# A change to a kernel

A Trainium2 kernel in raw Bass. Each change is traced through the code before it is run; then its result is given, and at the end why.

## The inputs

From the reference program:

~~~python
D_MODEL = 1024
BATCH = 1
SEQ = 256
DEPTH = 2
HEAD_DIM = 64
ROT_DIM = HEAD_DIM // 4
ROPE_THETA = 500000.0
NORM_EPS = 1e-6
NEG_INF = -1e30
MOBA_HEADS = 8
MOBA_BLOCK = 256
MOBA_TOPK = 3
MOBA_Q_CHUNK = 32
NSA_HEADS = 8
NSA_KV_HEADS = 2
NSA_GROUP = NSA_HEADS // NSA_KV_HEADS
NSA_CMP_LEN = 32
NSA_CMP_STRIDE = 16
NSA_CMP_HIDDEN = 256
NSA_SEL_BLOCK = 64
NSA_SEL_TOPK = 16
NSA_WINDOW = 512
NSA_Q_CHUNK = 32
NSA_FORCE = 1e4
DIFF_HEADS = 8
DIFF_QK_DIM = HEAD_DIM
DIFF_V_DIM = 2 * HEAD_DIM
DIFF_Q_CHUNK = 128
FFN_HIDDEN = -(-8 * D_MODEL // (3 * 256)) * 256
MOBA_W = MOBA_HEADS * HEAD_DIM
NSA_Q_W = NSA_HEADS * HEAD_DIM
NSA_KV_W = 3 * 2 * NSA_KV_HEADS * HEAD_DIM
NSA_GATE_W = 3 * NSA_HEADS
SPARSE_IN = 3 * MOBA_W + NSA_Q_W + NSA_KV_W + NSA_GATE_W
SPARSE_SPLITS = [MOBA_W, 2 * MOBA_W, 3 * MOBA_W, 3 * MOBA_W + NSA_Q_W, 3 * MOBA_W + NSA_Q_W + NSA_KV_W]
SPARSE_OUT = MOBA_W + NSA_Q_W
DIFF_OUT = DIFF_HEADS * DIFF_V_DIM
DEPTH_2 = 1
GRID_W = 64
EPS = 1e-6
def setup_inputs(seed=0):
    out = dict(first_inputs(seed))
    for name, value in second_inputs(seed + 1).items():
        if name != "x":
            out[name + "_2"] = value
    return out
def setup_inputs(seed=0):
    import zlib
    import numpy as np
    out = dict(_drawn_inputs(seed))
    spreads = {}
    factors = {'attn_norm': 3.66,
     'moba_q_norm': 8.0,
     'moba_k_norm': 8.0,
     'nsa_q_norm': 8.0,
     'nsa_k_norm': 8.0,
     'nsa_cmp_pos': 6.029,
     'diff_q_norm': 7.973,
     'diff_k_norm': 8.0,
     'diff_out_norm': 4.986,
     'ctx_2': 2.796,
     'c_ctx_2': 4.506,
     'ada_b_2': 3.192,
     'norm_g_2': 5.607,
     'dn_norm_g_2': 8.0,
     'final_g_2': 2.799}
    for name, (base, spread) in spreads.items():
        noise = np.random.default_rng([zlib.crc32(name.encode()), seed]).standard_normal(out[name].shape)
        drawn = base * np.exp(spread * noise) if base else spread * noise
        out[name] = jnp.asarray(drawn.astype(out[name].dtype))
    for name, factor in factors.items():
        out[name] = (out[name] * factor).astype(out[name].dtype)
    return out
~~~

## The kernel

This version passes the check below. Parts that the changes do not touch are left out, as marked.

~~~python
import math
from contextlib import ExitStack
import concourse.bass as bass
import numpy as np
from concourse import mybir
ALU = mybir.AluOpType
ACT = mybir.ActivationFunctionType
AX = mybir.AxisListType
F32 = mybir.dt.float32
F32R = mybir.dt.float32r
I32 = mybir.dt.int32
U32 = mybir.dt.uint32
P = 128
D = 1024
# ... lines 15 to 22 left out
HEAD = 64
ROT = HEAD // 4
HALF = ROT // 2
# ... lines 26 to 32 left out
Z_MQ, Z_MK, Z_MV, Z_NQ, Z_KV, Z_GATE = 0, 512, 1024, 1536, 2048, 2816
KV_BRANCH, KV_VALUE = 256, 128
DIFF_LAM_INIT = 0.8 - 0.6 * float(np.exp(-0.3 * 1))
DN_HEADS = 8
# ... lines 37 to 68 left out
        self.of, self.at = of, 0
# ... lines 70 to 98 left out
class Modulation:
    def __init__(self, nc, k, st, weights, vectors, first, last, slots=None):
# ... lines 101 to 115 left out
        for part, _ in self.parts():
            pool.memset(part, 0.0).then_inc(self.zeroed, 1)
    def load_bias(self, sp):
        for n, (part, bias) in enumerate(self.parts()):
            sp.wait_ge(self.zeroed, n + 1)
            sp.dma_start(part[1:2, :], bias.unsqueeze(0)).then_inc(self.bias_loaded, 16)
    def load(self, sp, chunk):
        at = chunk - self.first
# ... lines 124 to 127 left out
        to = self.slots[at % len(self.slots)].rearrange("p (j n) -> p j n", n=WIDE)
        sp.dma_start(to, row_chunk(self.weights, chunk)).then_inc(self.w_loaded[at % len(self.slots)], 16)
    def fold(self, dve, chunk):
        at = chunk - self.first
# ... lines 132 to 166 left out
        to = self.slot(j)[:, 0:self.sources[j].shape[-1]]
# ... lines 168 to 190 left out
def opening(nc, k, ins, weights, gain, bias_row, feed):
    with Stage(nc, "open") as st:
# ... lines 193 to 196 left out
        turns = st.sb("turns", [P, TT, HALF])
# ... lines 198 to 209 left out
        c_ready, product, summed, squared, mean_ready, root_ready, h_ready, turned, hi_ready, copied = (
            st.sem(n) for n in ("c_ready", "product", "summed", "squared", "mean_ready", "root_ready", "h_ready",
# ... lines 212 to 220 left out
        block = st.block()
# ... lines 222 to 274 left out
        def _(pe):
# ... lines 276 to 281 left out
            pe.transpose(psum[:, 0, 0:6 * KT], gain_rows[:], k["ident"][0:6 * KT, 0:6 * KT]).then_inc(columns_turned, 1)
# ... lines 283 to 301 left out
        def _(dve):
            step = InOrder(dve, dve_done)
            dve.wait_ge(tables, 1)
            dve.tensor_copy(cb[:], silu_c.unsqueeze(2).broadcast_to([P, KT, P])).then_inc(c_ready, 1)
# ... lines 306 to 325 left out
            dve.tensor_copy(turns[:], rest[:, 0]).then_inc(reduced, 1)
            dve.wait_ge(squared, TT)
# ... lines 328 to 349 left out
            def low(n):
                dve.wait_ge(hi_ready, n + 1)
                dve.tensor_tensor(target(k["h_lo"], n), turned_tile(n), target(k["h_hi"], n).bitcast(F32),
                                  ALU.subtract).then_inc(copied, 1)
# ... lines 354 to 364 left out
        def _(act):
            act.dma_start(bias_row[0:1, 0:AW], bias[0:AW].unsqueeze(0)).then_inc(b_loaded, 16)
# ... lines 367 to 379 left out
            for t in range(TT):
                act.activation(h[:, t, :], x[:, t, :], ACT.Square, accum_out=ss[:, t:t + 1]).then_inc(squared, 1)
# ... lines 382 to 402 left out
class TurnedNorm:
# ... lines 404 to 407 left out
        self.half = st.sb(f"{name}_half", [P, TT])
# ... lines 409 to 415 left out
    def turn(self, pe, c):
        if c >= 4:
            pe.wait_ge(self.filled, c - 3)
        for t in range(TT):
            if c == 0:
                pe.wait_ge(self.diag_ready, t + 1)
            last = pe.matmul(self.bank(c)[:, t * P:(t + 1) * P], self.x[:, t, c * P:(c + 1) * P], self.diag[:, t, :],
                             start=True, stop=True)
        last.then_inc(self.turned, 1)
# ... lines 425 to 438 left out
    def halves(self, pool):
# ... lines 440 to 444 left out
    def factors(self, dve):
        dve.wait_ge(self.root_ready, 1)
        for t in range(TT):
            dve.tensor_scalar(self.diag[:, t, :], self.k["ident"][:], self.ss[:, t:t + 1], None, ALU.mult).then_inc(self.diag_ready, 1)
# ... lines 449 to 454 left out
def turn(nc, k, name, z, blocks, out_t, transfers=()):
    with Stage(nc, name) as st:
        banks = 6
        psum = st.ps("psum", [P, banks, CW])
        turned, copied = st.sem("turned"), st.sem("copied")
        moved = st.sem("moved")
        pairs = [blocks[i:i + 2] for i in range(0, len(blocks), 2)]
        block = st.block()
        @block.sync
        def _(sp):
            for to, of, arrived in transfers:
                sp.dma_start(to, of).then_inc(arrived, 16)
        def bank_free(pe, n):
            if n >= banks:
                prior = n - banks
                pe.wait_ge(copied if prior % 2 == 0 else moved, prior // 2 + 1)
# ... lines 471 to 475 left out
        def _(pe):
            for n, pair in enumerate(pairs):
                bank_free(pe, n)
                for b, col in enumerate(pair):
                    for t in range(TT):
                        last = pe.transpose(psum[:, n % banks, b * S + t * P:b * S + (t + 1) * P],
                                            z[:, t, col:col + P], k["ident"][:])
                last.then_inc(turned, 1)
        @block.vector
        def _(dve):
            for n in range(0, len(pairs), 2):
                dve.wait_ge(turned, n + 1)
                dve.tensor_copy(*source(n)).then_inc(copied, 1)
        @block.scalar
        def _(act):
            for n in range(1, len(pairs), 2):
                act.wait_ge(turned, n + 1)
                act.copy(*source(n)).then_inc(moved, 1)
def project(nc, k, name, h_t, chunks, feed, residual=None, out=None, ada=None, row=None, feeds=(), ahead=None):
    with Stage(nc, name) as st:
        beside = Modulation(nc, k, st, *ada) if ada else None
        sums = Sums(nc, k, st, row[0], row[1], 2) if row else None
        columns = Columns(st, k, "ahead", *ahead, k["cols"]) if ahead else None
        pcols = st.ps("pcols", [P, 2 * KT]) if ahead else None
        halves = list(range(ada[2], ada[3])) if ada else []
# ... lines 501 to 508 left out
        block = st.block()
# ... lines 510 to 527 left out
        def _(sp):
            for j in range(len(chunks)):
                if j >= ring:
                    sp.wait_ge(w_split, PIECES + j - ring)
                    feed.load(sp, j)
                for n in halves_at(j, len(chunks)):
                    beside.load(sp, halves[n])
                if j == 0 and ada:
                    beside.load_bias(sp)
            for feed_ahead in feeds:
                feed_ahead.begin(sp)
        if ada:
            @block.gpsimd
            def _(pool):
                beside.zero(pool)
        @block.tensor
        def _(pe):
# ... lines 545 to 567 left out
            if columns:
                pe.wait_ge(beside.folded, len(halves))
                columns.make(pe, pcols, (0,))
        @block.vector
        def _(dve):
            low_w(dve, 0)
            if sums:
                dve.wait_ge(sums.moved, len(sums.jobs))
# ... lines 576 to 618 left out
def project_heads(nc, k, name, chunks, groups, feed, z, ada, fold_slots, transfers=(), norm=None):
    with Stage(nc, name) as st:
# ... lines 621 to 624 left out
        for _, _, _, gain in groups:
            if not any(gain is g for g in known):
                known.append(gain)
        heads = [n // span for _, span, n, _ in groups for _ in range(span)]
        ends, at = {}, -1
# ... lines 630 to 632 left out
        most, final = max(heads), len(heads) - 1
# ... lines 634 to 649 left out
        gains_loaded, squared, summed, mean_ready, root_ready, factor_ready, rotated = (st.sem(n) for n in (
            "gains_loaded", "squared", "summed", "mean_ready", "root_ready", "factor_ready", "rotated"))
        jobs = [(j, t) for j in range(len(chunks)) for t in range(TT)]
        block = st.block()
# ... lines 654 to 683 left out
        def _(pool):
            if norm:
                norm.halves(pool)
                norm.roots(pool)
                pool.wait_ge(norm.split, KT)
            beside.zero(pool)
# ... lines 690 to 722 left out
        def _(dve):
# ... lines 724 to 731 left out
            def mean(j):
                n = heads[j]
                dve.wait_ge(squared, j + 1)
# ... lines 735 to 795 left out
        def _(act):
# ... lines 797 to 802 left out
            def square(j):
# ... lines 804 to 807 left out
                act.activation(sq[:, :, 0:width], in_banks(j)[:, :, 0:width], ACT.Square).then_inc(squared, 1)
# ... lines 809 to 848 left out
def compress(nc, k, z, q_t, pc_t, vc, gates, small, w1, w1_loaded, w2, w2_loaded, ada):
    G = 2
    N = G * NCMP
    with Stage(nc, "cmp") as st:
# ... lines 853 to 855 left out
        (silu_c, row, _), = ada[1]
# ... lines 857 to 882 left out
        block = st.block()
        @block.sync
        def _(sp):
            for n, chunk in enumerate(folded + summed):
                if n >= 2 + len(folded):
                    sp.wait_ge(row_summed, n - 1 - len(folded))
                elif n >= 2:
                    sp.wait_ge(beside.folded, n - 1)
                beside.fetch(sp, n, chunk)
                if n == 1:
                    beside.load_bias(sp)
        @block.gpsimd
        def _(pool):
            pool.memset(warm[:], 0.0).then_inc(warm_ready, 1)
            beside.zero(pool)
# ... lines 898 to 981 left out
        def _(dve):
# ... lines 983 to 985 left out
            step(dve.tensor_reduce(stack[:], k["ident"][:].rearrange("p (j n) -> p n j", n=GROUP), AX.X, ALU.add))
# ... lines 987 to 1019 left out
            dve.tensor_tensor(sc[:], sc[:], mx[:].unsqueeze(3).broadcast_to(wide), ALU.subtract).then_inc(shifted, 1)
# ... lines 1021 to 1025 left out
            dve.tensor_tensor(sc[:], sc[:], sm[:].unsqueeze(3).broadcast_to(wide), ALU.mult).then_inc(p_ready, 1)
# ... lines 1027 to 1030 left out
def sparse_attention(nc, k, z, zt, pc_t, vc, gates, o_t, feeds):
# ... lines 1032 to 1038 left out
    with Stage(nc, "attn") as st:
# ... lines 1040 to 1050 left out
        block = st.block()
        parts = ((0, P), (P, SC))
        halves = (slice(0, HEAD), slice(HEAD, P))
        ends = [u for u, pair in enumerate(pairs) if pair[5] != "first"]
        @block.sync
        def _(sp):
            for feed in feeds:
                feed.begin(sp)
# ... lines 1059 to 1164 left out
def experts(nc, k, name, feeds, halved, hid_done, kept, table, g, ins, out):
# ... lines 1166 to 1169 left out
    with Stage(nc, name) as st:
# ... lines 1171 to 1175 left out
        py = st.ps("py", [P, TT * 2, CW])
        finished, warm_set, warmed, g_loaded, squared, mean_ready, root_ready, inverted, ready, written = (
            st.sem(n) for n in ("finished", "warm_set", "warmed", "g_loaded", "squared", "mean_ready", "root_ready",
# ... lines 1179 to 1184 left out
        block = st.block()
# ... lines 1186 to 1228 left out
        def _(pool):
            pool.memset(warm[:], 1.0).then_inc(warm_set, 1)
        @block.scalar
        def _(act):
# ... lines 1233 to 1248 left out
            for t in range(TT):
                act.wait_ge(summed, t + 1)
                act.activation(tmp[t], x[:, t, :], ACT.Square, accum_out=ss[:, t:t + 1]).then_inc(squared, 1)
# ... lines 1252 to 1254 left out
        def _(dve):
# ... lines 1256 to 1290 left out
            def mean(t):
                dve.wait_ge(squared, t + 1)
# ... lines 1293 to 1310 left out
def sparse_layer(nc, k, ins, mod, next_mod, gain, ring, feed_up, feeds):
    x = k["x"]
    c = k["silu_c"][:, 0, :]
    with Stage(nc, "l0") as st:
        m = [mod[:, i * D:(i + 1) * D] for i in range(6)]
        with Stage(nc, "l0a") as sa:
# ... lines 1317 to 1319 left out
            with Stage(nc, "l0b") as sb:
# ... lines 1321 to 1346 left out
                blocks = [Z_MQ + i * P for i in range(4)] + [Z_MK + i * P for i in range(4)]
# ... lines 1348 to 1373 left out
def swiglu(nc, name, k, feeds, h_split, x, ahead, gate, ada, row, feeds_ahead):
# ... lines 1375 to 1379 left out
    with Stage(nc, name) as st:
        sums = Sums(nc, k, st, row, (10, 11), 2) if row is not None else None
# ... lines 1382 to 1387 left out
        py = st.ps("py", [P, TT * 2, CW])
# ... lines 1389 to 1401 left out
        block = st.block()
        step = 2 * D // PIECES
# ... lines 1404 to 1410 left out
        def _(sp):
            feed_v.begin(sp)
            for i in range(tiles):
                if i >= ring:
                    split(sp, i - ring)
                    feed_u.load(sp, i)
                    sp.wait_ge(v_split, i - ring + 1)
                    feed_v.load(sp, i)
                if 2 <= i < chunks + 2:
                    beside.load(sp, first + i - 2)
                if i == 1:
                    beside.load_bias(sp)
            for n in range(ring):
                split(sp, tiles - ring + n)
                for feed in feeds_ahead:
                    feed.load(sp, n)
        @block.gpsimd
        def _(pool):
            norm.halves(pool)
            norm.roots(pool)
            pool.wait_ge(norm.split, KT)
            beside.zero(pool)
# ... lines 1433 to 1528 left out
        def _(dve):
# ... lines 1530 to 1573 left out
            if sums:
                dve.wait_ge(sums.moved, len(sums.jobs))
# ... lines 1576 to 1594 left out
        block = st.block()
        if made:
            @block.tensor
            def _(pe):
                made.sum(pe)
                columns.make(pe, pcols)
# ... lines 1601 to 1603 left out
        def _(sp):
            sp.dma_start(g[:], gain.partition_broadcast(P)).then_inc(loaded, 16)
            for feed in feeds:
                feed.begin(sp)
        @block.scalar
        def _(act):
            if gate is not None:
                act.activation(gate, gate, ACT.Silu).then_inc(gated, 1)
            act.wait_ge(mean_ready, 1)
            act.activation(ss[:], ss[:], ACT.Sqrt).then_inc(root_ready, 1)
            if made:
                made.move(act)
# ... lines 1616 to 1634 left out
def diff_attention(nc, k, ins, z, zt, row, gate, weights, feeds, ahead):
# ... lines 1636 to 1638 left out
    with Stage(nc, "diff") as st:
# ... lines 1640 to 1643 left out
        half = st.sb("half", [P, TT])
# ... lines 1645 to 1670 left out
        block = st.block()
        @block.sync
        def _(sp):
            sp.dma_start(lp[:].rearrange("p a d -> p (a d)"), ins["diff_lambda"].partition_broadcast(P)
                         ).then_inc(loaded, 16)
            sp.dma_start(g[:], ins["diff_out_norm"].unsqueeze(1)).then_inc(g_loaded, 16)
            for h in range(HEADS):
                if h >= ring:
                    sp.wait_ge(w_split, h - ring + 1)
                sp.dma_start(w[:, h % ring].rearrange("p (j n) -> p j n", n=WIDE),
                             weights[:, :, h * WIDE:(h + 1) * WIDE].rearrange("j p n -> p j n")
                             ).then_inc(w_loaded[h % ring], 16)
            for feed in feeds:
                feed.begin(sp)
# ... lines 1685 to 1770 left out
        def _(dve):
# ... lines 1772 to 1807 left out
            def mean(h):
                s = ss[:, h % 2, :]
                dve.wait_ge(squared, h + 1)
# ... lines 1811 to 1835 left out
        def _(act):
# ... lines 1837 to 1853 left out
            def square(h):
# ... lines 1855 to 1860 left out
                last.then_inc(squared, 1)
# ... lines 1862 to 1909 left out
TILES = 2 * TT
def delta_qkv(nc, k, ins, h_t, q_t, k_t, v_t, v_tok, feed, columns_c):
    with Stage(nc, "dnqkv") as st:
# ... lines 1913 to 1931 left out
        blocks = 3 * KT
        block = st.block()
        @block.sync
        def _(sp):
            sp.dma_start(ctx[:], ins["ctx"].rearrange("(t p) d -> p t d", p=P)).then_inc(ctx_loaded, 16)
            sp.dma_start(taps[:], ins["dn_conv"]).then_inc(taps_loaded, 16)
            for b in range(ring, blocks):
                if b == ring:
                    sp.wait_ge(w_split_first, 1)
                else:
                    sp.wait_ge(w_split, b - ring)
                feed.load(sp, b)
        @block.gpsimd
        def _(pool):
            norm.halves(pool)
            norm_c.halves(pool)
            norm.roots(pool)
            pool.wait_ge(norm.diag_ready, TT)
            for b in range(1, blocks):
                if b == 2:
                    norm_c.roots(pool)
                pool.wait_ge(w_hi_ready, b + 1)
                pool.tensor_tensor(w_lo[:, b % 2, :], feed.slot(b), w_hi[:, b % 2, :].bitcast(F32), ALU.subtract
                                   ).then_inc(w_split, 1)
# ... lines 1956 to 2054 left out
def delta_gates(nc, k, ins, h_t, q_t, k_tok, dg, small, chunks, feed, out, spare):
# ... lines 2056 to 2060 left out
    with Stage(nc, "dngate") as st:
# ... lines 2062 to 2090 left out
        turns = [(t, v) for t in range(TILES) for v in range(3 if t < TT else 2)]
        square_q = spare.rearrange("p (h s) -> p h s", h=DN_HEADS)
        jobs = [(j, t) for j in range(len(chunks)) for t in range(TT)]
        ring = feed.ring
        block = st.block()
# ... lines 2096 to 2100 left out
        def _(sp):
            for j in range(ring, len(chunks)):
                sp.wait_ge(w_split, PIECES + j - ring)
                feed.load(sp, j)
        @block.gpsimd
        def _(pool):
            pool.memset(eps[:, 0:1], EPS).then_inc(made, 1)
            pool.memset(eps[:, 1:2], EPS * P).then_inc(made, 1)
            for n in range(2 * TILES):
                of = k_tok[:, n // 2, n % 2 * CW:(n % 2 + 1) * CW]
                if n >= 2:
                    pool.wait_ge(k_summed, n - 1)
                pool.tensor_tensor(square_k[:, n % 2], of, of, ALU.mult).then_inc(k_squared, 1)
        @block.tensor
        def _(pe):
# ... lines 2116 to 2145 left out
            for t in range(TT):
                for h in range(DN_HEADS):
                    at = t * DN_HEADS + h
# ... lines 2149 to 2154 left out
            for d in range(2):
                heads = slice(d * DN_HEADS, (d + 1) * DN_HEADS)
                pe.matmul(pg.rearrange("p (t n) -> p t n", t=TILES)[:, :, heads], k["incl"][:, d, :], a[:, :, heads],
                          start=True, stop=True)
            pe.wait_ge(norm_logged, 1)
            pe.matmul(pl[:, 0:TILES * DH], k["ones"][:], a[:].rearrange("p t n -> p (t n)"), start=True,
                      stop=True).then_inc(sums, 1)
# ... lines 2162 to 2164 left out
            for n, (t, v) in enumerate(turns):
                last = pe.transpose(pr[:, n // 4, n % 4 * P:(n % 4 + 1) * P],
                                    parts[:, t, v].rearrange("p a n -> p (a n)").bitcast(F32), k["ident"][:])
# ... lines 2168 to 2171 left out
        def _(act):
# ... lines 2173 to 2198 left out
            act.activation(log_q[:].rearrange("p t h -> p (t h)"), pq[:, 0:TT * DN_HEADS], ACT.Ln, bias=eps[:, 1:2],
# ... lines 2200 to 2202 left out
            act.copy(zero[:], k["ident"][:, 0:1]).then_inc(zeroed, 1)
            act.wait_ge(zeroed, 1)
            act.activation(parts[:].rearrange("p t v a n -> p (t v a n)"), zero[:].broadcast_to([P, TILES * 3 * P]),
# ... lines 2206 to 2223 left out
        def _(dve):
# ... lines 2225 to 2244 left out
            dve.tensor_reduce(stack[:], k["ident"][:].rearrange("p (j n) -> p n j", n=2 * DH), AX.X, ALU.add
# ... lines 2246 to 2251 left out
            step(dve.tensor_tensor(a[:], ba[:, :, DH:2 * DH], dt[:].unsqueeze(1).broadcast_to(wide), ALU.add))
# ... lines 2253 to 2269 left out
            dve.scalar_tensor_tensor(a[:], a[:], -1.0, la[:].unsqueeze(1).broadcast_to(wide), ALU.mult,
# ... lines 2271 to 2273 left out
            for d in range(2):
                heads = slice(d * DN_HEADS, (d + 1) * DN_HEADS)
                step(dve.tensor_scalar(len_k[:, :, heads], sum_k[:], -0.5, None, ALU.mult))
                step(dve.tensor_scalar(len_q[:, :, heads], log_q[:], -0.5, None, ALU.mult))
            step(dve.tensor_tensor(low_b[:], low_b[:], len_k[:], ALU.add))
            take(0)
            dve.wait_ge(sums, 1)
# ... lines 2281 to 2298 left out
            for v, n in ((0, 4), (1, 4), (2, len(turns) - 8)):
                step(dve.tensor_copy(rows[:, 4 * v:4 * v + n, :], pr[:, v, 0:n * P].rearrange("p (n s) -> p n s", n=n)))
            take(6)
def delta_matrices(nc, k, dg, q_t, k_t, at_m, qd, ada, spare):
    units = [(pair, h) for pair in range(TILES // 2) for h in range(0, DN_HEADS, 2)]
# ... lines 2304 to 2306 left out
    with Stage(nc, "dnmat") as st:
# ... lines 2308 to 2311 left out
        eye = st.sb("eye", [P, P], F32R)
# ... lines 2313 to 2321 left out
        block = st.block()
# ... lines 2323 to 2325 left out
        def _(sp):
            for chunk in range(ada[2], ada[3]):
                beside.load(sp, chunk)
        @block.tensor
        def _(pe):
# ... lines 2331 to 2347 left out
            for j, (u, d, kind) in enumerate(jobs):
# ... lines 2349 to 2356 left out
                head = d * DN_HEADS + h0
                pe.matmul(bank, eye[:], masks[:, kind, d, :].unsqueeze(1).broadcast_to([P, 4, P]), start=True,
                          stop=False)
                for m, t in enumerate(tiles):
                    pe.matmul(four[:, :, m, :], rows[:, row_of(t, 0), :], minus[:, head:head + 2, :], start=False, stop=False)
                for n in range(2):
                    last = pe.matmul(bank[:, n * S:(n + 1) * S], sel[:, head + n, :],
# ... lines 2364 to 2366 left out
        def _(dve):
            dve.tensor_tensor(pick[:], k["ident"][:, 0:DH], k["ident"][:, DH:2 * DH], ALU.add).then_inc(sel_made, 1)
            dve.wait_ge(sel_made, 1)
            dve.tensor_copy(sel[:], pick[:].unsqueeze(2).broadcast_to([P, DH, P])).then_inc(sel_ready, 1)
            for j, (u, d, kind) in enumerate(jobs):
                pair, h0 = units[u]
                grid = (pgram if kind else pkq)[:, u % 2, :].rearrange("p (h t s) -> p h t s", h=2, t=2)
                to = (at_m if kind else qd)[:, 2 * pair:2 * pair + 2, d, h0:h0 + 2, :].rearrange("p t h s -> p h t s")
                dve.wait_ge(grams, u + 1)
                dve.wait_ge(decays, j + 1)
                dve.tensor_tensor(to, grid, dt[:, j % RING], ALU.mult).then_inc(used, 1)
                if j in fold_after:
                    beside.fold(dve, fold_after[j])
        @block.scalar
        def _(act):
            act.copy(eye[:], k["ident"][:]).then_inc(mask_ready, 1)
            act.copy(masks[:, 0], k["decay_mask"][:]).then_inc(mask_ready, 1)
            act.copy(masks[:, 1], k["strict"][:]).then_inc(mask_ready, 1)
            act.wait_ge(sel_made, 1)
            act.activation(minus[:], pick[:].unsqueeze(2).broadcast_to([P, DH, P]), ACT.Copy, scale=-1.0
                           ).then_inc(sel_ready, 1)
            for j in range(len(jobs)):
                act.wait_ge(summed, j + 1)
                if j >= RING:
                    act.wait_ge(used, j - RING + 1)
                act.activation(dt[:, j % RING].rearrange("p h t s -> p (h t s)"), pexp[:, j % BANKS, :], ACT.Exp
                               ).then_inc(decays, 1)
def delta_inverse(nc, k, at_m):
    levels = 5
    BLK = P // 2
    phases = ["turn"] + list(range(levels + 1)) + ["off", "merge"]
    lag = 4
    ticks = []
    for n in range(len(phases) * TILES + lag):
        for d in range(2):
            at = n - lag * d
            if 0 <= at < len(phases) * TILES:
                ticks.append((d, at // len(phases), phases[at % len(phases)]))
    with Stage(nc, "dninv") as st:
        eye = st.sb("eye", [P, BLK])
        y_full = st.sb("y_full", [P, 2, DN_HEADS, P])
        xy = st.sb("xy", [P, 2, DN_HEADS, 2, BLK])
        yi = st.sb("yi", [P, 2, 2, DN_HEADS, BLK])
        s = st.sb("s", [P, 2, DN_HEADS, BLK])
# ... lines 2411 to 2443 stand in the diff
                        x, y = xy[src, d, head, 0, :], xy[src, d, head, 1, :]
                    if step < levels - 1:
                        pe.matmul(out[dst, head, 0, :], y, x, start=True, stop=True)
# ... lines 2447 to 2472 stand in the diff
                        last = pe.matmul(pxy[own, d, 1, cols], y_full[other, d, h, own], m[other, h, other],
# ... lines 2474 to 2481 stand in the diff
                    last.then_inc(merged[d], 1)
                else:
                    if phase < levels:
                        square(d, g, phase)
                    if phase:
                        apply(d, g, phase)
        @block.scalar
        def _(act):
            for d, g, phase in ticks:
                m = at_m[:, g, d]
# ... lines 2492 to 2548 stand in the diff
    n_jobs = len(jobs)
    FIRST, LAST = 4, n_jobs - 4
    with Stage(nc, "dnrec") as st:
        state = st.sb("state", [P, 2, 2, 4, P])
        rhs = st.sb("rhs", [P, 2, 4, P])
        kd = st.sb("kd", [P, 2, 4, P])
        vn = st.sb("vn", [P, 2, 4, P])
        bv = st.sb("bv", [P, 2, 4, P])
        faded = st.sb("faded", [P, 2, 4, P])
        tmp = st.sb("tmp", [P, 2, 4, P])
        pks = st.ps("pks", [P, 2, CW])
        pqs = st.ps("pqs", [P, CW])
        pvn = st.ps("pvn", [P, CW])
        psu = st.ps("psu", [P, 2, CW])
        poi = st.ps("poi", [P, 2, CW])
        recalled, bv_ready, rhs_ready, q_ready, kd_ready, v_new, vn_ready, updated, decayed, \
            state_ready, out_made, out_done, dve_done = (st.sem(n) for n in (
                "recalled", "bv_ready", "rhs_ready", "q_ready", "kd_ready", "v_new", "vn_ready",
                "updated", "decayed", "state_ready", "out_made", "out_done", "dve_done"))
        block = st.block()
        def four(ap):
            return ap.rearrange("p (h s) -> p h s", h=4)
        def factor(what, i):
            t, d, g = jobs[i]
            v = dg[what][:, t, d * DN_HEADS + g * 4:d * DN_HEADS + g * 4 + 4]
            return v.unsqueeze(2).broadcast_to([P, 4, P])
        def outs(i):
            return sum(1 for t, _, _ in jobs[:i] if t < TT)
        @block.tensor
        def _(pe):
            def recall(i):
# ... lines 2580 to 2634 left out
        def _(pool):
            for i, (t, d, g) in enumerate(jobs[:LAST]):
                if i >= 2:
                    pool.wait_ge(updated, i - 1)
                pool.tensor_tensor(kd[:, i % 2], k_tok[:, t, g * 4 * P:(g + 1) * 4 * P].rearrange(
                    "p (h s) -> p h s", h=4), factor("exp_rest", i), ALU.mult).then_inc(kd_ready, 1)
                if i < FIRST:
                    continue
                pool.wait_ge(state_ready, i - 1 if i >= FIRST + 2 else i - 3)
                pool.tensor_tensor(faded[:, i % 2], state[:, d, g], factor("exp_last", i), ALU.mult
                                   ).then_inc(decayed, 1)
        @block.scalar
        def _(act):
            def weighed(i):
# ... lines 2649 to 2651 left out
                elif i >= FIRST + 2:
                    act.wait_ge(rhs_ready, i - 5)
                for h in range(4):
                    n = d * DN_HEADS + g * 4 + h
# ... lines 2656 to 2658 left out
            def recalled_q(i):
# ... lines 2660 to 2665 left out
                for h in range(4):
                    n = d * DN_HEADS + g * 4 + h
# ... lines 2668 to 2685 left out
        def _(dve):
# ... lines 2687 to 2696 left out
            def finish(i):
# ... lines 2698 to 2702 left out
                elif i < LAST:
# ... lines 2704 to 2723 left out
def turn_back(nc, k, name, pairs, feeds, transfers=()):
    with Stage(nc, name) as st:
        banks = 6
        psum = st.ps("psum", [P, banks, CW])
        turned, copied, moved = st.sem("turned"), st.sem("copied"), st.sem("moved")
        jobs = [(v_t, out, t, g) for v_t, out in pairs for t in range(TILES) for g in range(2)]
        block = st.block()
        @block.sync
        def _(sp):
            for to, of, arrived in transfers:
                sp.dma_start(to, of).then_inc(arrived, 16)
            for feed in feeds:
                feed.begin(sp)
        @block.tensor
        def _(pe):
            for n, (v_t, _, t, g) in enumerate(jobs):
                if n >= banks:
                    prior = n - banks
                    pe.wait_ge(copied if prior % 2 == 0 else moved, prior // 2 + 1)
                for h in range(4):
                    last = pe.transpose(psum[:, n % banks, h * P:(h + 1) * P],
                                        v_t[g][:, h, t * P:(t + 1) * P], k["ident"][:])
                last.then_inc(turned, 1)
        @block.vector
        def _(dve):
            for n in range(0, len(jobs), 2):
                _, out, t, g = jobs[n]
                dve.wait_ge(turned, n + 1)
                dve.tensor_copy(out[:, t, g * CW:(g + 1) * CW], psum[:, n % banks, :]).then_inc(copied, 1)
        @block.scalar
        def _(act):
            for n in range(1, len(jobs), 2):
                _, out, t, g = jobs[n]
                act.wait_ge(turned, n + 1)
                act.copy(out[:, t, g * CW:(g + 1) * CW], psum[:, n % banks, :]).then_inc(moved, 1)
def delta_layer(nc, k, ins, mod, modc, free, feed_qkv):
    x = k["x"]
    m = [mod[:, i * D:(i + 1) * D] for i in range(6)]
    with Stage(nc, "dn") as st:
        o = modc[:].rearrange("p (t d) -> p t d", t=TT)
        gate = mod[:, 0:2 * D].rearrange("p (t d) -> p t d", t=TT)
        with Stage(nc, "dna") as sa:
            q_t = free[:, TILES * D:6 * D].rearrange("p (h s) -> p h s", h=DN_HEADS)
            k_t = sa.sb("k_t", [P, DN_HEADS, XC])
# ... lines 2768 to 2791 left out
            at_m = sa.sb("at_m", [P, TILES, 2, DN_HEADS, P])
            qd = sa.sb("qd", [P, TT, 2, DN_HEADS, P])
            delta_matrices(nc, k, dg, q_t, k_t, at_m, qd,
                           ((ins["ada_w2"], ins["ada_b2"]), [(k["silu_c"][:, 1, :], mod, 6 * D)], 20, 24), modc[:])
            delta_inverse(nc, k, at_m)
            delta_recurrence(nc, k, dg, q_t, k_t, k_tok, v_tok, at_m, qd, o)
def delta_out(nc, k, ins, mod, modc, h_t, chunks, feed, feeds):
# ... lines 2799 to 2803 left out
    turn(nc, k, "dnot", o, [i * P for i in range(KT)], h_t)
    project(nc, k, "dnout", h_t, chunks, feed, residual=(k["x"], m[2]), feeds=feeds)
def peer_scores(nc, k, ins, scores, keys, feed, copies, transfers, full):
    with Stage(nc, "pq") as st:
        ring = feed.ring
        per = WIDE // P
        blocks = 16
        n_chunks = blocks // per
# ... lines 2812 to 2821 left out
        keys_loaded, w_hi_ready, w_split, product, q_ready, scored, stored, copied = (
            st.sem(n) for n in ("keys_loaded", "w_hi_ready", "w_split", "product", "q_ready", "scored", "stored",
                                "copied"))
        block = st.block()
# ... lines 2826 to 2831 left out
        def _(sp):
            for j in range(ring, n_chunks):
                split(sp, j - ring)
                feed.load(sp, j)
            sp.dma_start(keys, ins["peer_keys"]).then_inc(keys_loaded, 16)
            for to, of in copies:
                sp.dma_start(to, of).then_inc(copied, 16)
            for to, of, arrived in transfers:
                sp.dma_start(to, of).then_inc(arrived, 16)
            sp.wait_ge(copied, 16 * len(copies))
# ... lines 2842 to 2845 left out
        def _(pool):
            norm.halves(pool)
            norm.roots(pool)
# ... lines 2849 to 2929 left out
def peer_hidden(nc, k, ins, scores, work, chosen, table, raw, halved, hidden, feeds):
# ... lines 2931 to 2933 left out
    tiles, ring, kept, per, hots, banks = NKEYS, 3, 3, 4, 2, 5
    by_vector = (0, 6, 10, 14, 18, 25, 32, 40, 47)
    more = 2
# ... lines 2937 to 2957 left out
    with Stage(nc, "route") as st:
# ... lines 2959 to 2968 left out
        gate_ready, equal_ready, hot, product, copied, stored, v_split = (
            st.sem(n) for n in ("gate_ready", "equal_ready", "hot", "product", "copied", "stored", "v_split"))
        block = st.block()
# ... lines 2972 to 2985 left out
        def _(sp):
            for i in range(ring, tiles):
                if i >= 2 * ring:
                    split(sp, i - ring)
                sp.dma_start(u[:, i % ring, :], ins["peer_u"][i]).then_inc(u_loaded[i % ring], 16)
            for b in range(kept):
                sp.wait_ge(hid_kept_done[b], 16 * 2)
            feed_h.begin(sp)
            for j in range(ring):
                split(sp, tiles - ring + j)
                feed_v.load(sp, j)
        @block.gpsimd
        def _(pool):
            for i in range(tiles):
                if i in by_vector:
                    continue
                pool.wait_ge(u_hi_ready, PIECES + i)
                pool.tensor_tensor(u_lo[:, i % ring, :], raw_u(i), u_hi[:, i % ring, :].bitcast(F32),
                                   ALU.subtract).then_inc(u_split, 1)
        @block.vector
        def _(dve):
# ... lines 3007 to 3047 left out
            def store(i):
                for half in range(2):
                    n = 2 * i + half
                    dve.wait_ge(copied, n + 1)
# ... lines 3052 to 3061 left out
            for t in range(TT):
# ... lines 3063 to 3071 left out
                dve.tensor_tensor(gate, top[:, t], top[:, t, :, 0:1].broadcast_to(three), ALU.subtract).then_inc(shifted, 1)
# ... lines 3073 to 3089 left out
                dve.tensor_tensor(gate, gate, total[:].unsqueeze(2).broadcast_to(three), ALU.mult).then_inc(picked, 1)
# ... lines 3091 to 3110 left out
        def _(act):
# ... lines 3112 to 3130 left out
            def low_table(i):
                for half in range(2):
                    n = 2 * i + half
                    act.wait_ge(product, n + 1)
                    act.copy(places(i, half), psum[:, n % banks, :, 1, :]).then_inc(copied, 1)
# ... lines 3136 to 3194 left out
    half = P * NKEYS
    with Stage(nc, "all") as pst:
        k = {name: pst.sb(name, [P, P]) for name in ("ident", "ones", "iota")}
# ... lines 3198 to 3314 left out
~~~

## The check

Each version is built for the chip and then run in the instruction-level simulator with its race detector on. The run must end, and the outputs must be finite and agree with the reference within bounds. A version can fail by a data race, a semaphore race, a deadlock, NaN or inf, wrong values, a read of memory that it has not written, or a refusal by the build. The simulator fills memory that was never written with NaN and refuses most reads of bytes that still belong to an earlier tile. The race detector takes semaphore waits and drains, with what follows from them, as order. Queue order serves between TensorE's matmuls and transposes, except in the row-tile case below; on another engine it does not order a compute instruction's write after an earlier compute instruction's read, whatever the distance. It also counts as data races, when nothing orders them, two engines on one PSUM bank and 32-partition quadrant, reads included; two matmuls from different row tiles of one tiling mode into one bank and quadrant; and two Pool instructions in which different Q7 cores both read or both write the same 16 partitions, the cores being counted from each operand's start partition. A wait on an engine's compute instruction covers its earlier compute instructions. Most reads of SBUF or PSUM bytes last written under another tensor's name are refused, padding included.

## Change 1, to the kernel above

~~~diff
--- before.py
+++ after.py
@@ -2411,33 +2411,45 @@
         pxy = st.ps("pxy", [P, 2, 2, CW])
         psum = st.ps("psum", [P, 2, 2, CW])
         eye_ready = st.sem("eye_ready")
-        squared, applied, merged, copied, yi_ready, s_ready, yv_ready, inverse_ready = (
+        squared, applied, merged, copied_act, copied_dve, yi_ready, yi_last, s_ready_act, s_ready_dve, inverse_ready = (
             [st.sem(f"{n}{d}") for d in range(2)] for n in (
-                "squared", "applied", "merged", "copied", "yi_ready", "s_ready", "yv_ready", "inverse_ready"))
+                "squared", "applied", "merged", "copied_act", "copied_dve", "yi_ready", "yi_last", "s_ready_act",
+                "s_ready_dve", "inverse_ready"))
         vt, yv = (xy[:, :, 4 * i:4 * i + 4, :, :].rearrange("p d h a n -> p d (h a) n") for i in range(2))
         halves = (slice(0, BLK), slice(BLK, P))
+        straight, crossed = slice(0, 4), slice(4, 8)
         block = st.block()
         def powers(d):
             return pxy[:, d].rearrange("p m (h a n) -> p (m h) a n", h=4, a=2)
         def sums(d):
             return psum[:, d, :, 0:4 * BLK].rearrange("p m (h n) -> p m h n", h=4)
+        def by_bank(v):
+            return v.rearrange("p (m h) n -> p m h n", m=2)
         @block.tensor
         def _(pe):
             def blocks(step):
                 for h in range(4):
                     for head in (h, h + 4):
+                        cross = head // 4
                         for b in range(2):
-                            flips = step - 1 if head >= 4 and 1 <= step <= 4 else 0
-                            turns = 1 if head >= 4 and 1 <= step <= 4 else 0
-                            yield head, (b + flips) % 2, (b + flips + turns) % 2
+                            yield head, halves[(b + step * cross) % 2], halves[(b + (step + 1) * cross) % 2]
+            def turn(d, g):
+                m = at_m[:, g, d]
+                for h in range(DN_HEADS):
+                    last = pe.transpose(pxy[:, d, h // 4, h % 4 * P:(h % 4 + 1) * P], m[:, h, :], k["ident"][:])
+                last.then_inc(squared[d], 1)
+                if g:
+                    pe.wait_ge(inverse_ready[d], g)
+                for head, src, dst in blocks(0):
+                    last = pe.matmul(sums(d)[dst, head // 4, head % 4, :], k["ident"][src, src], m[src, head, src],
+                                     start=True, stop=True)
+                last.then_inc(applied[d], 1)
             def square(d, g, step):
                 out = powers(d)
                 m = at_m[:, g, d]
-                pe.wait_ge(copied[d], 11 * g + 1 + 2 * step)
-                if step:
-                    pe.wait_ge(yi_ready[d], 10 * g + 2 * step)
-                for head, a, b in blocks(step):
-                    src, dst = halves[a], halves[b]
+                pe.wait_ge(copied_act[d], 7 * g + 1 + step)
+                pe.wait_ge(copied_dve[d], 7 * g + 1 + step)
+                for head, src, dst in blocks(step):
                     if step == 0:
                         x, y = m[src, head, src], y_full[src, d, head, src]
                     else:
@@ -2447,26 +2459,25 @@
                     last = pe.matmul(out[dst, head, 1, :], x, y, start=True, stop=True)
                 last.then_inc(squared[d], 1)
             def apply(d, g, step):
-                pe.wait_ge(yi_ready[d], 10 * g + 2 * step)
-                pe.wait_ge(s_ready[d], 6 * g + step)
-                if step == 1 and g:
-                    pe.wait_ge(inverse_ready[d], g)
-                for head, a, b in blocks(step):
-                    src, dst = halves[a], halves[b]
+                if step < levels:
+                    pe.wait_ge(yi_ready[d], 8 * g + 2 * step)
+                else:
+                    pe.wait_ge(yi_last[d], g + 1)
+                pe.wait_ge(s_ready_dve[d], 5 * g + step)
+                if step >= 2:
+                    pe.wait_ge(s_ready_act[d], 4 * g + step - 1)
+                for head, src, dst in blocks(step):
                     last = pe.matmul(sums(d)[dst, head // 4, head % 4, :], yi[src, d, step % 2, head, :],
                                      s[src, d, head, :], start=True, stop=True)
                 last.then_inc(applied[d], 1)
-            pe.wait_ge(eye_ready, 1)
             for d, g, phase in ticks:
                 m = at_m[:, g, d]
                 own, other = halves[d], halves[1 - d]
                 if phase == "turn":
-                    for h in range(DN_HEADS):
-                        last = pe.transpose(pxy[:, d, h // 4, h % 4 * P:(h % 4 + 1) * P], m[:, h, :], k["ident"][:])
-                    last.then_inc(squared[d], 1)
+                    turn(d, g)
                 elif phase == "off":
-                    pe.wait_ge(copied[d], 11 * g + 10)
-                    pe.wait_ge(s_ready[d], 6 * g + 6)
+                    pe.wait_ge(copied_act[d], 7 * g + 6)
+                    pe.wait_ge(copied_dve[d], 7 * g + 6)
                     for h in range(DN_HEADS):
                         cols = slice(h * BLK, (h + 1) * BLK)
                         pe.matmul(pxy[own, d, 0, cols], m[own, h, own], k["ident"][own, own], start=True, stop=True)
@@ -2474,8 +2485,8 @@
                                          start=True, stop=True)
                     last.then_inc(squared[d], 1)
                 elif phase == "merge":
-                    pe.wait_ge(copied[d], 11 * g + 11)
-                    pe.wait_ge(yv_ready[d], g + 1)
+                    pe.wait_ge(copied_act[d], 7 * g + 7)
+                    pe.wait_ge(copied_dve[d], 7 * g + 7)
                     for h in range(DN_HEADS):
                         last = pe.matmul(psum[own, d, 0, h * BLK:(h + 1) * BLK], vt[own, d, h, :], yv[own, d, h, :],
                                          start=True, stop=True)
@@ -2492,57 +2503,72 @@
                 own = halves[d]
                 if phase == "turn":
                     act.wait_ge(squared[d], 7 * g + 1)
-                    act.copy(y_full[:, d], pxy[:, d].rearrange("p m (h n) -> p (m h) n", h=4)).then_inc(copied[d], 1)
+                    act.copy(y_full[:, d, straight], pxy[:, d, 0, :].rearrange("p (h n) -> p h n", h=4)
+                             ).then_inc(copied_act[d], 1)
                 elif phase == "off":
                     act.wait_ge(squared[d], 7 * g + 7)
                     act.copy(vt[own, d], pxy[own, d, 0, :].rearrange("p (h n) -> p h n", h=DN_HEADS)
-                             ).then_inc(copied[d], 1)
+                             ).then_inc(copied_act[d], 1)
                 elif phase == levels:
-                    act.wait_ge(applied[d], 5 * g + 5)
-                    act.copy(m[halves[0], :, halves[0]].rearrange("p (m h) n -> p m h n", m=2), sums(d)[halves[0]]
-                             ).then_inc(copied[d], 1)
-                elif phase != "merge" and phase < levels - 1:
-                    act.wait_ge(squared[d], 7 * g + 2 + phase)
-                    act.copy(xy[:, d, 0:4], powers(d)[:, 0:4]).then_inc(copied[d], 1)
-                    act.wait_ge(yi_ready[d], 10 * g + 2 * phase + 1)
-                    act.copy(xy[:, d, 4:8], powers(d)[:, 4:8]).then_inc(copied[d], 1)
+                    act.wait_ge(applied[d], 6 * g + 6)
+                    act.copy(by_bank(m[halves[0], :, halves[0]]), sums(d)[halves[0]]).then_inc(copied_act[d], 1)
+                elif phase != "merge":
+                    if phase < levels - 1:
+                        act.wait_ge(squared[d], 7 * g + 2 + phase)
+                        if phase:
+                            act.wait_ge(yi_ready[d], 8 * g + 2 * phase - 1)
+                        act.copy(xy[:, d, straight], powers(d)[:, straight]).then_inc(copied_act[d], 1)
+                    if phase:
+                        act.wait_ge(applied[d], 6 * g + 1 + phase)
+                        act.copy(s[:, d, straight], sums(d)[:, 0]).then_inc(s_ready_act[d], 1)
+        @block.gpsimd
+        def _(pool):
+            pool.wait_ge(eye_ready, 1)
+            for d, g, phase in ticks:
+                if phase in range(levels - 1):
+                    for copied, heads in ((copied_act, straight), (copied_dve, crossed)):
+                        pool.wait_ge(copied[d], 7 * g + 2 + phase)
+                        pool.tensor_tensor(yi[:, d, (phase + 1) % 2, heads, :], xy[:, d, heads, 1, :],
+                                           eye[:].unsqueeze(1).broadcast_to([P, 4, BLK]), ALU.add
+                                           ).then_inc(yi_ready[d], 1)
         @block.vector
         def _(dve):
             dve.tensor_tensor(eye[:], k["ident"][:, 0:BLK], k["ident"][:, BLK:P], ALU.add).then_inc(eye_ready, 1)
             dve.wait_ge(eye_ready, 1)
+            eyes = eye[:].unsqueeze(1).unsqueeze(1).broadcast_to([P, 2, 4, BLK])
             for d, g, phase in ticks:
                 m = at_m[:, g, d]
                 own, other = halves[d], halves[1 - d]
-                if phase == "off":
+                if phase == "turn":
+                    dve.wait_ge(squared[d], 7 * g + 1)
+                    dve.tensor_copy(y_full[:, d, crossed], pxy[:, d, 1, :].rearrange("p (h n) -> p h n", h=4)
+                                    ).then_inc(copied_dve[d], 1)
+                    dve.wait_ge(applied[d], 6 * g + 1)
+                    dve.scalar_tensor_tensor(by_bank(s[:, d]), sums(d), -1.0, eyes, ALU.mult, ALU.add
+                                             ).then_inc(s_ready_dve[d], 1)
+                elif phase == "off":
                     dve.wait_ge(squared[d], 7 * g + 7)
                     dve.tensor_copy(yv[own, d], pxy[own, d, 1, :].rearrange("p (h n) -> p h n", h=DN_HEADS)
-                                    ).then_inc(yv_ready[d], 1)
+                                    ).then_inc(copied_dve[d], 1)
                 elif phase == "merge":
                     dve.wait_ge(merged[d], g + 1)
                     dve.tensor_scalar(m[own, :, other], psum[own, d, 0, :].rearrange("p (h n) -> p h n", h=DN_HEADS),
                                       -1.0, None, ALU.mult).then_inc(inverse_ready[d], 1)
                 elif phase == levels:
-                    dve.wait_ge(applied[d], 5 * g + 5)
-                    dve.tensor_copy(m[halves[1], :, halves[1]].rearrange("p (m h) n -> p m h n", m=2),
-                                    sums(d)[halves[1]]).then_inc(s_ready[d], 1)
-                elif phase != "turn":
-                    if phase == 0:
-                        for half in halves:
-                            last = dve.scalar_tensor_tensor(
-                                s[half, d], m[half, :, half], -1.0,
-                                eye[half].unsqueeze(1).broadcast_to([BLK, DN_HEADS, BLK]), ALU.mult, ALU.add)
-                        last.then_inc(s_ready[d], 1)
+                    dve.wait_ge(applied[d], 6 * g + 6)
+                    dve.tensor_copy(by_bank(m[halves[1], :, halves[1]]), sums(d)[halves[1]]).then_inc(copied_dve[d], 1)
+                else:
                     dve.wait_ge(squared[d], 7 * g + 2 + phase)
-                    for n, heads in enumerate((slice(4, 8), slice(0, 4))):
-                        if n and phase < levels - 1:
-                            dve.wait_ge(copied[d], 11 * g + 2 + 2 * phase)
-                        dve.tensor_tensor(yi[:, d, (phase + 1) % 2, heads, :], powers(d)[:, heads, 1, :],
-                                          eye[:].unsqueeze(1).broadcast_to([P, 4, BLK]), ALU.add
-                                          ).then_inc(yi_ready[d], 1)
+                    if phase < levels - 1:
+                        if phase:
+                            dve.wait_ge(yi_ready[d], 8 * g + 2 * phase)
+                        dve.tensor_copy(xy[:, d, crossed], powers(d)[:, crossed]).then_inc(copied_dve[d], 1)
+                    else:
+                        dve.tensor_tensor(by_bank(yi[:, d, (phase + 1) % 2]), pxy[:, d].rearrange(
+                            "p m (h a n) -> p m h a n", h=4, a=2)[:, :, :, 1, :], eyes, ALU.add).then_inc(yi_last[d], 1)
                     if phase:
-                        dve.wait_ge(applied[d], 5 * g + phase)
-                        dve.tensor_copy(s[:, d].rearrange("p (m h) n -> p m h n", m=2), sums(d)
-                                        ).then_inc(s_ready[d], 1)
+                        dve.wait_ge(applied[d], 6 * g + 1 + phase)
+                        dve.tensor_copy(s[:, d, crossed], sums(d)[:, 1]).then_inc(s_ready_dve[d], 1)
 def delta_recurrence(nc, k, dg, q_t, k_t, k_tok, v_tok, inv_t, qd, o):
     order = {0: [2, 3, 0, 1], 1: [3, 2, 1, 0]}
     jobs = [(order[d][s], d, g) for s in range(TILES) for d in range(2) for g in range(2)]
~~~

### Trace

1. Hunks in order.
 - Semaphores: `copied` splits into `copied_act`/`copied_dve`, `s_ready` into `s_ready_act`/`s_ready_dve`; `yv_ready` goes and `yi_last` comes. Slices `straight` (heads 0-3, PSUM bank m=0) and `crossed` (heads 4-7, bank m=1) are added, with helper `by_bank`.
 - PE: `blocks` now yields slices. A new `turn` transposes and then multiplies identity by the diagonal blocks into `psum`. The waits in `square`, `apply`, off and merge are recounted, and `pe.wait_ge(eye_ready, 1)` goes.
 - ACT: copies only bank 0 of `pxy` and `psum`, except `vt` and the half-0 result.
 - Pool: a new block builds `yi` from `xy`.
 - DVE: copies bank 1, seeds `s` from PSUM, and writes the last `yi` from PSUM.

2. Counts per (d,g), levels=5. `squared`: turn 1, square steps 0..4 5, off 1, total 7. `applied`: turn 1, apply 1..5, total 6. `copied_act`: turn 1, phases 0..3 4, phase 5 1, off 1, total 7. `copied_dve`: turn 1, phases 0..3 4, phase 5 1, off 1, total 7. `yi_ready`: 2 per phase 0..3, total 8. `yi_last`: 1. `s_ready_dve`: turn 1, phases 1..4 4, total 5. `s_ready_act`: 4. `merged` 1, `inverse_ready` 1. All multipliers (7, 6, 7, 7, 8, 1, 5, 4) agree.

3. Block mapping. Old: for heads >= 4 and 1 <= step <= 4, src=(b+step-1)%2 and dst=(b+step)%2; otherwise src=dst=b. New: cross=1 gives src=(b+step)%2, dst=(b+step+1)%2, at every step, 0 included. Is the data where that says?
 - Step 0 square, crossed: src b, dst 1-b. x = `m[src, head, src]`, y = `y_full[src, d, head, src]`, so block b's square lands on half 1-b. Step 1: src=(b+1)%2, dst=b. Block b's powers are on half 1-b: consistent. Step s: block b sits on half (b+s)%2, as it should.
 - Sums: `turn` uses blocks(0), so block b goes from half b to half 1-b, and `s` holds block b on (b+1)%2. apply(1): src (b+1)%2, for both `yi` (from step 0 powers on 1-b) and `s`: consistent. dst (b+2)%2. apply(5): dst=(b+6)%2=b. So the final sum is on half b, the right one for `m[half, :, half]`. Square step 4: src (b+4), dst (b+5), and apply(5) reads src (b+5): consistent.

4. The seed. `k["ident"][src, src]` as lhsT gives identity.T @ m block = m block on half dst. Then `s = -1*m + eye`. The eye on half dst is the folded identity, `ident[:,0:64]+ident[:,64:128]`, 64x64 identity on either half. Correct. `m[src, head, src]` has 64 partitions and 64 columns: legal. The dtype of `at_m` is F32 by default, and identity F32 as in `off`.

5. Step 0 square needs `y_full` for all heads; ACT copies 0-3 on `copied_act` 7g+1, DVE 4-7 on `copied_dve` 7g+1, and `square` waits both at step 0. `powers(d)` rearranges "p m (h a n) -> p (m h) a n": 0:4 is bank 0. `y_full` `pxy[:, d, 0, :]` with h=4 gives n=128: matches.

6. PSUM banks of `pxy`. For phase p, the PE writes both banks of `pxy[:, d]` after `copied_act`, `copied_dve` >= 7g+1+p. For p=1..4 these cover the previous phase's evacuation, one copy by each engine. Transpose at turn g+1 overwrites `pxy` last read in off g: ACT `vt` (bank 0), DVE `yv` (bank 1). The merge waited `copied_*` 7g+7 on PE, and PE order puts turn g+1 after merge g. Phase "off" writes `pxy` after the phase 4 read by DVE (`yi_last`): PE waited `yi_last` g+1 in apply(5). Covered. For turn with g=0, nothing precedes.
 Do ACT and DVE meet in one bank? Phases 0..3 ACT takes bank 0 and DVE bank 1. Phase 4 only DVE reads both, after `squared` 7g+6; ACT's last `pxy` read finished before square(4) by the waits. Clean.

7. PSUM banks of `psum`. The seed matmul at turn g+1 overwrites rows of `psum` read at phase 5 (ACT half 0, DVE half 1) and at merge (DVE). `pe.wait_ge(inverse_ready[d], g)` covers merge's read; phase 5's reads by `copied_*` 7g+6 in off. apply(1) writes `psum` after `s_ready_dve` 5g+1, the seed's read. apply(2) writes after `s_ready_dve` 5g+2 and `s_ready_act` 4g+1, both readers of apply(1). apply(5): `s_ready_dve` 5g+5, `s_ready_act` 4g+4. Merge writes `psum[own, d, 0]` after `copied_*` 7g+7, which follow the phase 5 copies. At phase 5 ACT reads `sums(d)[halves[0]]` and DVE half 1: partitions 0-63 and 64-127, different quadrants. In phases 1..4 ACT bank 0, DVE bank 1.
 The matmuls at half row tiles: src half 0 and src half 1 are different row tiles. Can two write one bank and quadrant? At a given step, straight: src 0→dst 0, src 1→dst 1; crossed: src 0→dst 1, src 1→dst 0, in bank 1. Within a bank each quadrant is fed from one row tile per step. Between steps: crossed always maps src h to 1-h, at every step. So bank 1 always has dst 0 from src 1. The old code had straight mapping at steps 0 and 5, crossed between. Transposes at turn are full 128-row, a different tiling mode. Seed: same mapping as apply. Merge: own to own in bank 0, straight. Off: `pxy[own, d, 0]` from own; `pxy[own, d, 1]` from other; bank 1 src other→dst own, matching the crossed pattern. No conflict, and each step is separated by waits anyway.

8. `xy` writes. ACT phase p≥1 overwrites `xy[:, d, straight]`, read by square(p) on PE (covered by `squared` 7g+2+p) and by Pool phase p-1 (`yi_ready` 8g+2(p-1)+1 = 8g+2p-1). Matches. DVE waits 8g+2p for crossed. At phase 0 there is no Pool wait. `xy` was last touched in group g-1: Pool phase 3's reads finished by `yi_ready` 8(g-1)+8. PE apply(4) waited `yi_ready` 8g'+8, and `squared` 7g+2 comes from a later PE instruction. Covered transitively. But `vt` and `yv` alias `xy`: `vt` is heads 0-3 and `yv` heads 4-7, both d. Off writes `vt[own]` after `squared` 7g+7, by ACT; readers of `xy` were square(4) and Pool phase 3, both before off on PE. The merge reads of `vt`, `yv` must finish before phase 0 of g+1 overwrites: `squared` 7(g+1)+2 is later than merge on PE, whose instructions complete in program order. Also covered by `inverse_ready`.
 Is square(4) needing y? `if step < levels - 1` skips x output only; y output remains. DVE phase 4 reads only a=1. Pools use a=1. Good; a=0 of step 4 is not read.

9. `yi` slots. Pool phase p writes slot (p+1)%2; apply(p+1) reads `step % 2`: same. Pool phase p overwrites the slot read by apply(p-1). Pool waits `copied_act` 7g+2+p, whose ACT copy waited `squared` 7g+2+p, square(p) on PE. PE order: phase p-1 does square(p-1), apply(p-1); then square(p). So apply(p-1) precedes square(p). Covered. DVE `yi_last` at phase 4 writes slot 1, read by apply(3), before square(4); prior writer is Pool phase 2 in slot 1, `yi_ready` 8g+6 waited by PE in apply(3). DVE waited `squared` 7g+6. Fine. Pool phase 0 in g+1 writes slot 1, read by apply(5) of g: earlier on PE than square(0) of g+1. Fine. apply(4) reads slot 0 from Pool phase 3, `yi_ready` 8g+8. Good.

10. `s` writes. DVE seed of g+1 overwrites `s` read by apply(5) of g; it waits `applied` 6(g+1)+1. ACT-written straight heads of g were seen by PE (`s_ready_act` 4g+4), then `applied`. At phase p, DVE and ACT write after `applied` 6g+1+p, the matmuls of apply(p). ACT over the seed's bytes: covered by PE waits on `s_ready_dve` 5g+1.

11. `m` writes. ACT writes m half 0 diagonal and DVE half 1, after `applied` 6g+6. Readers before: transposes, seed, square(0), on PE earlier. Off reads m own/own and m[other, h, other] after both `copied` 7g+6. Off's `m[own, h, own]` is transposed into `vt`. Merge writes `m[own, :, other]` by DVE after `merged`. Does anything still read it? Only transposes. `y_full[other, d, h, own]` in off comes from y_full of both engines, present. y_full overwritten at turn g+1 after `squared` 7(g+1)+1, later than off. The DVE y_full write against ACT: heads disjoint.

12. Semaphore race: can `yi_ready[d]` be raised only by Pool? Yes; its two increments within a phase are in queue order, and an intermediate wait 8g+2p-1 means straight first: the tuple order is straight, crossed. Other sems each have one engine. `eye_ready` is waited by Pool and DVE. PE does not read eye. ACT does not.

13. Deadlock? Phase p on PE: square(p) needs copies of p-1, apply(p) needs Pool `yi` of p-1 and s copies of p-1. On ACT at phase p: copy `xy` (needs square(p), Pool p-1), then `s` (needs apply(p)). DVE same. At turn: DVE waits `applied` 6g+1, for which PE needs `inverse_ready` g, an earlier DVE instruction for that d. Two d streams follow the same tick order on all engines, so nothing waits on a later tick. Square(4) waits copied 7g+5; phase 4 DVE writes `yi_last`, apply(4) needs `s_ready_dve` 5g+4 (phase 3) and PE is not waiting for DVE phase 4. Apply(5) waits it. No cycle. ACT at phase 4: skips `xy`, copies `s`: `s_ready_act` 4g+4. ACT's phase 0: only xy. `phase != "merge"` excludes merge.
 `phase in range(levels - 1)` with strings is False: fine.

14. Operand legality. Pool `tensor_tensor` uses SBUF only. Both Pool instructions span 128 partitions, so each core keeps its own 16. DVE `scalar_tensor_tensor` reads one PSUM tensor and `eyes` from SBUF, shapes [P,2,4,64]. `sums(d)` is [P,2,4,64] with psum slice 0:256. `by_bank(s[:, d])`: [P,8,64] to [P,2,4,64]. `by_bank(m[halves[0], :, halves[0]])`: [64,8,64], strided, split of h only. `pxy[:, d].rearrange(...)[:, :, :, 1, :]` is [P,2,4,64]; both banks in one access, as the old `sums(d)` read did. `sums(d)[dst, head // 4, head % 4, :]` is 64 columns. `levels` is in scope. `halves` is defined before `blocks`.
 The unprinted end of the stage: does recurrence read `at_m` with Stage's closing order? Pool now joins the block; the block's end covers it.

15. NaN from unwritten bytes? ACT copies `powers(d)[:, straight]` for phases 0..3, both a=0 and a=1, step<4 writes a=0. Bank 0 rows all dst halves written. Bank 1 too. `psum` columns 0:256 of both banks: 4 heads × 64. Full.

16. Weighing: mapping, counts and buffers all close. The riskiest new access is Pool's read of `xy` against ACT's and DVE's next overwrite, closed by `act.wait_ge(yi_ready[d], 8 * g + 2 * phase - 1)` and `dve.wait_ge(yi_ready[d], 8 * g + 2 * phase)`. The forecast is that this version passes.

Verdict before the run: it passes the check (chance of passing: 88 in 100).

### Result

The version was refused by the build.

~~~text
AssertionError: scalar_tensor_tensor: in1 lowers to [[64, 128], [0, 2], [0, 4], [1, 64]], which has 3 free dimensions of more than one element; the compiler back end takes at most two besides the partition dimension (contiguous dimensions merge: slice or rearrange the operand so that they do, or issue one scalar_tensor_tensor per outer index) (the compiler back end: "ScalarTensorTensor instruction requires 2D or 3D inputs")
  line 3247, in program: delta_layer(nc, k, ins, mod, modc, mods[1], feed_qkv)
  line 2822, in delta_layer: delta_inverse(nc, k, at_m)
  line 2534, in delta_inverse: @block.vector
  line 2547, in _: dve.scalar_tensor_tensor(by_bank(s[:, d]), sums(d), -1.0, eyes, ALU.mult, ALU.add
~~~

## Trying a fix

The build refuses `in1` of the `scalar_tensor_tensor` that seeds `s`. `[64, 128]` is the partition dimension; the free dimensions are `[0, 2]`, `[0, 4]` and `[1, 64]`: three, where two are allowed. They come from `eyes`, which the change broadcasts twice, to `[P, 2, 4, BLK]`; its step-0 dimensions were left unmerged. The other operands fit: `by_bank(s[:, d])` is contiguous, and `sums(d)` is two runs of 4 * 64 = 256. The heads cannot form one dimension in `sums(d)`, since a bank is 512 apart, so the repair has to issue one instruction per bank, with one broadcast dimension each, and raise `s_ready_dve` once, on the last. The `yi_last` add also takes `eyes`, under another instruction; there 4 * 128 = 512 lets `powers(d)[:, :, 1, :]` hold all eight heads, so it gets the flat form too.

~~~diff
--- before.py
+++ after.py
@@ -2536,5 +2536,5 @@
             dve.tensor_tensor(eye[:], k["ident"][:, 0:BLK], k["ident"][:, BLK:P], ALU.add).then_inc(eye_ready, 1)
             dve.wait_ge(eye_ready, 1)
-            eyes = eye[:].unsqueeze(1).unsqueeze(1).broadcast_to([P, 2, 4, BLK])
+            eyes = eye[:].unsqueeze(1).broadcast_to([P, DN_HEADS, BLK])
             for d, g, phase in ticks:
                 m = at_m[:, g, d]
@@ -2545,6 +2545,8 @@
                                     ).then_inc(copied_dve[d], 1)
                     dve.wait_ge(applied[d], 6 * g + 1)
-                    dve.scalar_tensor_tensor(by_bank(s[:, d]), sums(d), -1.0, eyes, ALU.mult, ALU.add
-                                             ).then_inc(s_ready_dve[d], 1)
+                    for n, heads in enumerate((straight, crossed)):
+                        last = dve.scalar_tensor_tensor(s[:, d, heads], sums(d)[:, n], -1.0, eyes[:, heads],
+                                                        ALU.mult, ALU.add)
+                    last.then_inc(s_ready_dve[d], 1)
                 elif phase == "off":
                     dve.wait_ge(squared[d], 7 * g + 7)
@@ -2565,6 +2567,6 @@
                         dve.tensor_copy(xy[:, d, crossed], powers(d)[:, crossed]).then_inc(copied_dve[d], 1)
                     else:
-                        dve.tensor_tensor(by_bank(yi[:, d, (phase + 1) % 2]), pxy[:, d].rearrange(
-                            "p m (h a n) -> p m h a n", h=4, a=2)[:, :, :, 1, :], eyes, ALU.add).then_inc(yi_last[d], 1)
+                        dve.tensor_tensor(yi[:, d, (phase + 1) % 2], powers(d)[:, :, 1, :], eyes, ALU.add
+                                          ).then_inc(yi_last[d], 1)
                     if phase:
                         dve.wait_ge(applied[d], 6 * g + 1 + phase)
~~~

Each seed instruction now has two free dimensions in `in1`, `[0, 4]` and `[1, 64]`, and the `yi_last` add has `[0, 8]` and `[1, 64]`. The two seeds write disjoint heads, and the single increment on the second keeps `s_ready_dve` at 5 per group while covering the first. No buffer or wait moves. The remaining risk is a fault in the new order that the build error hid; the counts and the half mapping recount cleanly, so passing is likely. Chance of passing: 86 in 100.

The patched version passed the check.

The pass confirms that two per-bank seeds with one increment on the second satisfy the build and keep every printed count; the patched version was not run on a chip. It removes the refused operand and adds no wait. "has to issue one instruction per bank" is too strict: the message also allows rearranging the operand. The `yi_last` hunk was not tested alone, so nothing shows that it was needed.

## Why change 1 failed

The rule that decides the case comes from the build's message: `scalar_tensor_tensor` takes at most two free dimensions of more than one element, counted after contiguous ones merge. Before the change each call worked on one half of the partitions and broadcast `eye[half]` over the heads with a single `unsqueeze(1)`, so it stayed at two.

On a chip. The build refuses this version, so no program exists and nothing reaches a chip.

The trace in hindsight. Step 14 went wrong. It wrote "DVE `scalar_tensor_tensor` reads one PSUM tensor and `eyes` from SBUF, shapes [P,2,4,64]" and took matching shapes and memories as legality, without lowering each operand to step and count pairs or asking how many free dimensions this instruction takes. For the last `yi` write it leaned on the old `sums(d)` read, but that was a `tensor_copy`, a different instruction with no broadcast operand, so it says nothing of how many free dimensions an operand like `eyes` may have. Step 1 also has a slip on which nothing turns: it names `vt` as an exception to ACT's copies from bank 0, but `vt` is copied from `pxy[own, d, 0, :]`, which is bank 0.

The printed removed lines offered the comparison: the old `scalar_tensor_tensor` used `eye[half].unsqueeze(1).broadcast_to([BLK, DN_HEADS, BLK])`, one call per half. The second `unsqueeze(1)` in `eyes` was the new element. The limit itself is stated in the message.

The counts of step 2 and the block mapping of step 3 hold, and the patched version passed with both unchanged.

To carry over. When a change widens a `scalar_tensor_tensor` operand, above all a broadcast with an added `unsqueeze`, write each operand as step and count pairs, merge only contiguous dimensions, and check that at most two free ones of more than one element remain. The message here counts the broadcast dimensions `[0, 2]` and `[0, 4]` as two, so nested broadcasts should not be counted as merged. A precedent from `tensor_copy` does not establish this.
